# A change to a kernel

A Trainium2 kernel in raw Bass. Each change is traced through the code before it is run; then its result is given, and at the end why.

## The inputs

From the reference program:

~~~python
D_MODEL = 1024
BATCH = 1
SEQ = 512
DEPTH = 1
CHUNK = 64
Q_BLOCK = 128
HEAD_DIM = 64
N_DIFF_HEADS = 4
N_SB_HEADS = 8
DIFF_WIDTH = N_DIFF_HEADS * 2 * HEAD_DIM
SB_WIDTH = N_SB_HEADS * HEAD_DIM
MIX_WIDTH = DIFF_WIDTH + SB_WIDTH
IN_WIDTH = 3 * MIX_WIDTH
D_FF = 4 * D_MODEL
ROPE_THETA = 10000.0
NORM_EPS = 1e-6
N_MOD = 6
DEPTH_2 = 2
N_MIXERS = 2
EXPAND = 2
D_INNER = EXPAND * D_MODEL
CONV_WIDTH = 31
CONV_IN_PROJ = 3 * D_INNER
RET_HEADS = 4
RET_QK_DIM = D_MODEL // RET_HEADS
RET_V_DIM = D_INNER // RET_HEADS
RET_IN_PROJ = 2 * RET_HEADS * RET_QK_DIM + 2 * D_INNER
CHUNK_2 = 128
ROPE_BASE = 10000.0
EPS = 1e-6
N_CONV_LAYERS = (DEPTH_2 + 1) // 2
N_RET_LAYERS = DEPTH_2 // 2
_first_inputs = second_inputs
_narrow_inputs = second_inputs
M_HEADS = 8
M_DQK = 64
M_DV = 128
M_QK = M_HEADS * M_DQK
M_V = M_HEADS * M_DV
M_CONV = 4
S_HEADDIM = 64
S_INNER = D_MODEL
S_HEADS = S_INNER // S_HEADDIM
S_GROUPS = 4
S_STATE = 128
S_CONV = 4
D_FF_3 = 2752
FFN_CONV = 3
def setup_inputs(seed=0):
    out = dict(first_inputs(seed))
    for name, value in second_inputs(seed + 1).items():
        if name != "x":
            out[name + "_2"] = value
    for name, value in third_inputs(seed + 2).items():
        if name != "x":
            out[name + "_3"] = value
    return out
def setup_inputs(seed=0):
    import zlib
    import numpy as np
    out = dict(_drawn_inputs(seed))
    spreads = {}
    factors = {'mix_norm_g': 3.235, 'lambda_q1': 5.858, 'lambda_k2': 8.0, 'diff_subln_g': 4.43}
    for name, (base, spread) in spreads.items():
        noise = np.random.default_rng([zlib.crc32(name.encode()), seed]).standard_normal(out[name].shape)
        drawn = base * np.exp(spread * noise) if base else spread * noise
        out[name] = __import__('jax').numpy.asarray(drawn.astype(out[name].dtype))
    for name, factor in factors.items():
        out[name] = (out[name] * factor).astype(out[name].dtype)
    return out
~~~

## The kernel

This version passes the check below. Parts that the changes do not touch are left out, as marked.

~~~python
import math
from contextlib import ExitStack, contextmanager
import concourse.bass as bass
import numpy as np
from concourse import mybir
F32 = mybir.dt.float32
F32R = mybir.dt.float32r
I32 = mybir.dt.int32
ALU = mybir.AluOpType
ACT = mybir.ActivationFunctionType
AX_X = mybir.AxisListType.X
ds = bass.ds
P = 128
S = 512
NB = S // P
D = 1024
KC = D // P
# ... lines 18 to 32 left out
EXP_AND_LOG = "natural_log_exp_and_others"
def constants():
# ... lines 35 to 44 left out
    sq = {
# ... lines 46 to 70 left out
def _two_pi_parts():
    rest, parts = 2.0 * math.pi, []
# ... lines 73 to 82 left out
def col(st, name, c, rows=P):
# ... lines 84 to 86 left out
def sems(nc, ctx, prefix, names):
    taken = {s.num for s in FINISHED}
    made = []
    for n in names.split():
        s = ctx.enter_context(nc.semaphore(f"{prefix}_{n}"))
        while s.num in taken:
            s = ctx.enter_context(nc.semaphore(f"{prefix}_{n}_instead_of_{s.num}"))
        made.append(s)
    CURRENT.extend(made)
    SEMS_OF.setdefault(id(ctx), []).extend(made)
    return made
class Part:
    def __init__(self, ctx):
        self.ctx, self.programs, self.inner = ctx, {}, []
# ... lines 101 to 110 left out
def meeting(nc, name):
    ctx = ExitStack()
    met, = sems(nc, ctx, name, "met")
# ... lines 114 to 142 left out
        before = meeting(nc, f"{name}{n}")
        for engine in ("sync", "gpsimd"):
# ... lines 145 to 165 left out
def load_parts(nc, st, t):
    ctx = ExitStack()
    (cleared, const_in, rows_in, x_in, turned, params_out, xt_turned, x_out,
     lam_done, c_in, c_act, squares_in, first_rows_in, skip_in) = sems(
# ... lines 170 to 174 left out
    moves, r, st.col0 = [], 0, {}
# ... lines 176 to 178 left out
        st.col0[name] = r
# ... lines 180 to 222 left out
    def _(act):
# ... lines 224 to 233 left out
        for c in range(KC):
            act.wait_ge(xt_turned, c + 1)
            act.activation(st.X[:, c, :], st.PS[:, c % 4, :], ACT.Copy).then_inc(x_out, 1)
# ... lines 237 to 291 left out
    def _(act):
        act.wait_ge(turned, 2)
        act.activation(st.params[:, P:5 * P], st.PS[:, 4, :], ACT.Copy)
        act.activation(st.params[:, 5 * P:n_rows], st.PS[:, 5, 0:tail_rows], ACT.Copy).then_inc(params_out, 1)
# ... lines 296 to 312 left out
def modulation_parts(nc, st, t, c_act, first_turned, norm_sum):
    ctx = ExitStack()
# ... lines 315 to 317 left out
    landed = sems(nc, ctx, "ada", " ".join(f"landed{s}" for s in range(N)))
    free = sems(nc, ctx, "ada", " ".join(f"free{s}" for s in range(N)))
    asked, added, by_pe, later_added, later_summed = sems(
# ... lines 321 to 329 left out
    part, rest, later_v = (Part(c) for c in (ctx, ExitStack(), ExitStack()))
# ... lines 331 to 351 left out
    def _(pe):
        column = lambda n, b: st.PS[:, 6, 2 * n + b:2 * n + b + 1]
        def add_up(k):
            pe.wait_ge(added, k + 1)
# ... lines 356 to 385 left out
    def _(dve):
        dve.wait_ge(c_act, 1)
        for k, n in enumerate(by_dve):
            dve.wait_ge(landed[n % N], 16 * (n // N) + 16)
            accumulate(dve, SLOT(n % N), sums[:, 2 * k, :], sums[:, 2 * k + 1, :])
            dve.drain().then_inc(added, 1)
# ... lines 392 to 399 left out
    @rest.vector
# ... lines 401 to 417 left out
    def sum_later(n0, n1):
        sums_of = Part(ExitStack())
        @sums_of.tensor
        def _(pe):
            pe.wait_ge(later_added, n1)
            for n in range(n0, n1):
                for b in range(2):
                    mm = pe.matmul(st.PS[:, 6, 2 * (first + n) + b:2 * (first + n) + b + 1],
                                   later_sums[:, n, b * P:(b + 1) * P], st.ones[:, 0:1], start=True, stop=True)
# ... lines 427 to 437 left out
    return part, rest, load_later, later_v, later_pe, later_end, first_slot_read
def norm_part(nc, st, name, src, width, eps, gain, shift=None, out=None, split=None, centre=False,
              silu=False, times=None, tmp=None, scratch=None, src_ready=None, banks=(4, 5), banks_free=None):
    ctx = ExitStack()
    n = len(src)
    squared, added, rstd_in, scaled = sems(nc, ctx, name, "squared added rstd scaled")
    total, centred = sems(nc, ctx, name, "total centred") if centre else [None, None]
    silued, timed = sems(nc, ctx, name, "silued timed") if silu else [None] * 2
    hi_in, lo_in = sems(nc, ctx, name, "hi lo") if split else [None, None]
    scratch = st.spare[:, 0:6, :] if scratch is None else scratch
    mean, rstd = (scratch[:, k, :] for k in (4, 5))
    NSQ = 4
    TOTAL, SUMSQ = (st.PS[:, k, :] for k in banks)
    sq = scratch[:, 0:NSQ, :]
# ... lines 452 to 454 left out
    part.out_ready = lambda c: (scaled, c + 1)
    part.ready = lambda k: (lo_in, k + 1)
    @part.tensor
    def _(pe):
        if banks_free:
            pe.wait_ge(*banks_free())
        if centre:
            for c in range(n):
                pe.wait_ge(*src_ready(c))
                mm = pe.matmul(TOTAL, st.ones, src[c], start=(c == 0), stop=(c == n - 1))
            mm.then_inc(total, 1)
        for c in range(n):
            pe.wait_ge(squared, c + 1)
            pe.matmul(SUMSQ, st.ones, sq[:, c % NSQ, :], start=(c == 0), stop=(c == n - 1)).then_inc(added, 1)
    @part.scalar
    def _(act):
        act.drain()
        for c in range(n):
            if centre:
                act.wait_ge(centred, c + 1)
            elif src_ready:
                act.wait_ge(*src_ready(c))
            if c >= NSQ:
                act.wait_ge(added, c - NSQ + 1)
            act.activation(sq[:, c % NSQ, :], src[c], ACT.Square).then_inc(squared, 1)
        act.wait_ge(added, n)
        act.activation(sq[:, 0, :], SUMSQ, ACT.Ln, bias=st.eps_col(eps), scale=1.0 / width)
        act.drain()
        act.activation(rstd, sq[:, 0, :], ACT.Exp, scale=-0.5).then_inc(rstd_in, 1)
        def hi(c):
            if times:
                act.wait_ge(timed, c + 1)
            if shift and not silu and not out:
                act.activation(split[0][c], y[c], ACT.Identity, bias=shift[c]).then_inc(hi_in, 1)
            else:
                act.activation(split[0][c], y[c], ACT.Copy).then_inc(hi_in, 1)
        LAG = 3 if silu else 0
        for c in range(n + LAG):
            if c < n and (silu or split or shift_after):
                act.wait_ge(scaled, c + 1)
# ... lines 495 to 499 left out
            if split and c >= LAG:
                hi(c - LAG)
    @part.vector
    def _(dve):
        dve.drain()
        if centre:
            dve.wait_ge(total, 1)
            dve.tensor_scalar(mean, TOTAL, 1.0 / width, None, ALU.mult)
            dve.drain()
            for c in range(n):
                dve.tensor_tensor(src[c], src[c], mean, ALU.subtract).then_inc(centred, 1)
        dve.wait_ge(rstd_in, 1)
        b_folded = shift and not silu and not out
        def lo(c):
            dve.wait_ge(hi_in, c + 1)
            dve.scalar_tensor_tensor(split[1][c], y[c], shift[c] if b_folded else 0.0,
                                     split[0][c].bitcast(F32), ALU.add, ALU.subtract).then_inc(lo_in, 1)
        MULT, LO = 2, (5 if times else 3)
        dve.drain()
        for c in range(n + LO):
            if c < n:
                dve.scalar_tensor_tensor(y[c], src[c], gain[c], rstd, ALU.mult, ALU.mult).then_inc(scaled, 1)
# ... lines 522 to 524 left out
            if split and c >= LO:
                lo(c - LO)
    return part
def first_norm_parts(nc, st, src, eps, gain, shift, hi, lo, scratch, eps_in):
    ctx = ExitStack()
    squared, added, rstd_in, scaled, hi_in, lo_in = sems(nc, ctx, "n1", "squared added rstd scaled hi lo")
    sums, apply = Part(ctx), Part(ExitStack())
    SUMSQ, rstd = st.PS[:, 5, :], st.PS[:, 5, :]
    y = [st.PS[:, 4, :], st.PS[:, 7, :]]
    def norm_sum(pe, c):
        pe.wait_ge(squared, c + 1)
        pe.matmul(SUMSQ, st.ones, scratch[:, c % 4, :], start=(c == 0), stop=(c == KC - 1)).then_inc(added, 1)
    @sums.scalar
    def _(act):
        act.drain()
        for c in range(KC):
            if c >= 4:
                act.wait_ge(added, c - 3)
            act.activation(scratch[:, c % 4, :], src[c], ACT.Square).then_inc(squared, 1)
        act.wait_ge(added, KC)
        act.wait_ge(*eps_in)
        act.activation(scratch[:, 0, :], SUMSQ, ACT.Ln, bias=st.eps_col(eps), scale=1.0 / D)
        act.drain()
        act.activation(rstd, scratch[:, 0, :], ACT.Exp, scale=-0.5).then_inc(rstd_in, 1)
    @apply.scalar
    def _(act):
        for c in range(KC):
            act.wait_ge(scaled, c + 1)
            act.activation(hi[c], y[c % 2], ACT.Identity, bias=shift[c]).then_inc(hi_in, 1)
    @apply.vector
    def _(dve):
        def low(c):
            dve.wait_ge(hi_in, c + 1)
            dve.scalar_tensor_tensor(lo[c], y[c % 2], shift[c], hi[c].bitcast(F32),
                                     ALU.add, ALU.subtract).then_inc(lo_in, 1)
        dve.wait_ge(rstd_in, 1)
        dve.drain()
        for c in range(KC + 2):
# ... lines 563 to 565 left out
            if c < KC:
                dve.scalar_tensor_tensor(y[c % 2], src[c], gain[c], rstd, ALU.mult, ALU.mult).then_inc(scaled, 1)
    return sums, apply, norm_sum, lambda k: (lo_in, k + 1)
class EarlyNorm:
    def __init__(self, nc, st, name, src_seg, eps, gain, split, shift=None, inner=None, scratch=19):
        self.nc, self.st, self.src, self.eps, self.gain, self.split = nc, st, src_seg, eps, gain, split
        self.shift, self.inner = shift, inner
        self.ctx = ExitStack()
        (self.raw_hi, self.raw_lo, self.squared, self.added, self.total, self.rstd_in, self.made, self.hi_in,
         self.lo_in) = sems(
            nc, self.ctx, name, "raw_hi raw_lo squared added total rstd made hi lo")
        self.shift_total, self.last_total = (1, 2) if shift else (None, 1)
        self.first_made = KC + 1
        if inner:
            self.mixed, self.gained, self.rescaled = sems(nc, self.ctx, name, "mixed gained rescaled")
# ... lines 581 to 585 left out
        self.sq = [[A[:, scratch + 2 + 2 * k + j, :] for j in range(2)] for k in range(n)]
# ... lines 587 to 589 left out
        self.rstd = st.PS[:, 6, :]
        self.scales = [1.0] if not inner else [None, 1.0]
        src_seg.after = self.after_tile
# ... lines 593 to 595 left out
    def ready(self, k):
        return self.lo_in, k + 1
    def halves_of_squares(self, c):
        if c == 0:
            return self.acc
        if c >= 6:
            return [q[c - 6] for q in self.sq]
        return [self.st.PS[:, 4 + c % 2, :]] if not self.inner else [self.st.PS[:, 4 + k, :] for k in range(2)]
    def scalar(self, act):
        st, X = self.st, self.st.X
        def squares(c):
            act.wait_ge(*self.src.result_ready(c))
            if not self.inner and 3 <= c < 6:
                act.wait_ge(self.added, c - 2)
            if self.inner and 2 <= c < 6:
                act.wait_ge(self.added, c - 1)
            for k, out in enumerate(self.halves_of_squares(c)):
                ins = act.activation(out, X[:, c, :], ACT.Square,
                                     scale=self.inner[0][c] if self.inner and k == 0 else D ** -0.5)
            ins.then_inc(self.squared, 1)
        def raw(c):
            act.activation(self.RH[c], X[:, c, :], ACT.Copy, scale=self.gain[c]).then_inc(self.raw_hi, 1)
        act.preload_act_table_set(EXP_AND_LOG)
# ... lines 619 to 625 left out
        act.wait_ge(self.total, self.last_total)
# ... lines 627 to 633 left out
        act.activation(self.rstd, self.acc[0], ACT.Exp, scale=-0.5).then_inc(self.rstd_in, 1)
        act.activation(self.wide, self.acc[0], ACT.Exp, scale=-0.5).then_inc(self.rstd_in, 1)
        if self.inner:
            act.activation(self.inner[2], self.acc[1], ACT.Exp, scale=-0.5).then_inc(self.rstd_in, 1)
        for c in range(8):
            act.wait_ge(self.made, c + 1)
            y = st.PS[:, 4 + c % 2, :]
            if self.shift:
                act.activation(self.split[0][c], y, ACT.Identity, bias=self.shift[c]).then_inc(self.hi_in, 1)
            else:
                act.activation(self.split[0][c], y, ACT.Copy).then_inc(self.hi_in, 1)
        for c in range(8 * bool(self.inner)):
            act.activation(X[:, c, :], X[:, c, :], ACT.Copy, scale=self.inner[3][c]).then_inc(self.gained, 1)
    def raw_low(self, dve, c):
        dve.wait_ge(self.raw_hi, c + 1)
        dve.scalar_tensor_tensor(self.RL[c], self.st.X[:, c, :], self.gain[c], self.RH[c].bitcast(F32),
                                 ALU.mult, ALU.subtract).then_inc(self.raw_lo, 1)
    def after_tile(self, dve, i, p):
        for c in (4 * i + 2 * p, 4 * i + 2 * p + 1):
# ... lines 653 to 655 left out
            if c:
                dve.wait_ge(self.squared, c + 1)
# ... lines 658 to 660 left out
                ins.then_inc(self.added, 1)
    def vector(self, dve):
        st, X = self.st, self.st.X
# ... lines 664 to 666 left out
        if self.inner:
            e = self.inner[1]
            dve.wait_ge(self.total, self.last_total)
            dve.tensor_scalar(self.sq[1][0], self.sums[1], e, None, ALU.add)
            dve.tensor_scalar(self.acc[1], self.sums[1], e, None, ALU.add).then_inc(self.mixed, 1)
            dve.drain()
            dve.scalar_tensor_tensor(self.acc[0], self.sq[1][0], self.eps, self.sums[0],
                                     ALU.mult, ALU.add).then_inc(self.mixed, 1)
        dve.wait_ge(self.rstd_in, 1)
        def low(c):
            dve.wait_ge(self.hi_in, c + 1)
            dve.scalar_tensor_tensor(self.split[1][c], st.PS[:, 4 + c % 2, :], self.shift[c] if self.shift else 0.0,
                                     self.split[0][c].bitcast(F32), ALU.add, ALU.subtract).then_inc(self.lo_in, 1)
        for c in range(9):
            if c >= 2:
                low(c - 2)
                dve.drain()
            if c < 8:
                dve.scalar_tensor_tensor(st.PS[:, 4 + c % 2, :], X[:, c, :], self.gain[c], self.rstd,
                                         ALU.mult, ALU.mult).then_inc(self.made, 1)
        low(7)
    def tensor_shift(self, pe, wh, wl):
        if not self.shift:
            return
        vec, out = self.st.vec, self.st.PS[:, 7, :]
        for b in range(2):
            for k in range(KC):
                for n, w in enumerate((wh, wl)):
                    mm = pe.matmul(out[:, 2 * b:2 * b + 2], w[:, k, b * P:(b + 1) * P], vec[:, k, :],
                                   start=(k == 0 and n == 0), stop=(k == KC - 1 and n == 1))
        mm.then_inc(self.total, 1)
    def tensor_sums(self, pe):
        pe.wait_ge(self.added, 5)
        pe.wait_ge(self.squared, 8)
        for out, a, q in zip(self.sums, self.acc, self.sq):
            for n, x in enumerate((a, q[0], q[1])):
                mm = pe.matmul(out, self.st.ones, x, start=(n == 0), stop=(n == 2))
        mm.then_inc(self.total, 1)
    def take(self, dve, acc):
        st = self.st
        dve.wait_ge(self.rstd_in, 2)
        wide = self.wide.rearrange("p (o n) -> p o n", o=1).to_broadcast([P, 2, S])
        dve.tensor_tensor(self.first, acc, wide, ALU.mult)
        if self.shift:
            dve.wait_ge(self.total, self.shift_total)
            v = st.vec_sum
            dve.tensor_copy(v[:, 0:4], st.PS[:, 7, 0:4])
            dve.drain()
            parts = v[:, 0:4].rearrange("p (b n) -> p b n", n=2)
            dve.tensor_tensor(v[:, 4:6], parts[:, :, 0], parts[:, :, 1], ALU.add)
            dve.drain()
            for b in range(2):
                dve.tensor_scalar(self.first[:, b, :], self.first[:, b, :], v[:, 4 + b:5 + b], None, ALU.add)
# ... lines 720 to 734 stand in the diff
        scratch = st.spare if scratch is None else scratch
        spare = lambda k: scratch[:, k, :]
        bank = lambda k: st.PS[:, k, :]
        self.acc, self.rest, self.rest_sq = spare(0), spare(1), spare(2)
        self.sq = [spare(k) for k in ((3, 4, 5, 6, 12, 13, 14, 15) if pre else range(3, 11))]
        self.own = [spare(7), spare(9), spare(8), spare(9), spare(8), spare(9), spare(10), spare(11)]
        self.TOTAL, self.SUMSQ, self.REST = bank(4), bank(5), bank(7)
        self.pivot = self.offset = bank(6)
        self.square_mean = bank(4)
# ... lines 744 to 750 stand in the diff
        self.part.tensor(self.tensor)
        if split:
            self.beside = lambda pool, i, p: self.second_half(pool) if isinstance(i, int) and (i, p) == (0, 0) else None
        else:
            self.part.gpsimd(self.second_half)
    def ready(self, k):
        return self.lo_in, k + 1
    def after_tile(self, dve, i, p):
        X = self.st.X
        for c in (4 * i + 2 * p, 4 * i + 2 * p + 1):
            if not 1 <= c < self.EARLY:
                continue
            dve.drain()
            if self.pre:
                dve.wait_ge(self.gained, c + 1)
                dve.tensor_tensor(self.own[0], self.own[0], self.own[c], ALU.add)
            dve.tensor_tensor(self.acc, X[:, 0, :] if c == 1 else self.acc, X[:, c, :],
                              ALU.add).then_inc(self.added, 1)
        if (i, p) == (1, 0):
            dve.wait_ge(self.pivot_in, 1)
            for c in range(self.EARLY):
                dve.tensor_tensor(X[:, c, :], X[:, c, :], self.pivot, ALU.subtract).then_inc(self.centred, 1)
    def within_tile(self, pe, i, p, k):
        if (i, p) != (1, 1):
            return
        if k == self.sums_at:
# ... lines 777 to 804 stand in the diff
        if not self.pre:
            act.preload_act_table_set(EXP_AND_LOG)
        def own(c):
            act.wait_ge(*self.src.result_ready(c))
            if 3 <= c < 6:
                act.wait_ge(self.added, c - 2)
            act.activation(self.own[c], X[:, c, :], ACT.Square, scale=self.weight)
            act.drain()
            act.activation(X[:, c, :], X[:, c, :], ACT.Copy, scale=self.pre[0][c]).then_inc(self.gained, 1)
        def square(c):
            act.wait_ge(self.centred, c + 1)
            act.activation(self.sq[c], X[:, c, :], ACT.Square).then_inc(self.squared, 1)
        for c in range(self.EARLY if self.pre else 0):
            own(c)
        act.wait_ge(self.total, 1)
        act.activation(self.pivot, self.TOTAL, ACT.Copy, scale=1.0 / (self.EARLY * P)).then_inc(self.pivot_in, 1)
        for c in range(self.EARLY):
            square(c)
        for c in (6, 7) if self.pre else ():
# ... lines 824 to 829 stand in the diff
        act.activation(self.rstd, self.sq[0], ACT.Exp, scale=-0.5).then_inc(self.rstd_in, 1)
        if not self.split:
            for c in range(KC):
                act.wait_ge(self.scaled, c + 1)
                act.activation(X[:, c, :], X[:, c, :], ACT.Identity, bias=self.bias[c]).then_inc(self.hi_in, 1)
            return
        for c in range(KC):
            act.wait_ge(self.scaled, c + 1)
            act.activation(self.split[0][c], X[:, c, :], ACT.Identity, bias=self.bias[c]).then_inc(self.hi_in, 1)
        for c in range(KC):
            act.wait_ge(self.lo_in, c + 1)
# ... lines 841 to 847 stand in the diff
    def vector(self, dve):
        X = self.st.X
        dve.drain()
        for c in (6, 7):
            if self.pre:
# ... lines 853 to 867 stand in the diff
        dve.drain()
        def low(c):
            dve.wait_ge(self.hi_in, c + 1)
            dve.scalar_tensor_tensor(self.split[1][c], X[:, c, :], self.bias[c], self.split[0][c].bitcast(F32),
                                     ALU.add, ALU.subtract).then_inc(self.lo_in, 1)
        LAG = 1
        for c in range(KC + LAG):
            if c < KC:
                if c >= self.HALF:
                    dve.wait_ge(self.taken_off, c - self.HALF + 1)
                dve.scalar_tensor_tensor(X[:, c, :], X[:, c, :], self.gain[c], self.rstd,
                                         ALU.mult, ALU.mult).then_inc(self.scaled, 1)
            if c >= LAG and self.split:
                low(c - LAG)
def vector_halves(st, dve, columns):
    dve.tensor_copy(st.vec[:, :, 0], columns)
    dve.drain()
    dve.tensor_tensor(st.vec[:, :, 1], columns, st.vec[:, :, 0].bitcast(F32), ALU.subtract)
def split_part(nc, st, name, src, hi, lo):
    ctx = ExitStack()
    made, hi_in, lo_in = sems(nc, ctx, name, "made hi lo")
    part = Part(ctx)
    part.ready = lambda k: (lo_in, k + 1)
    @part.scalar
    def _(act):
        act.wait_ge(made, 1)
        for c in range(len(src)):
            act.activation(hi[c], src[c], ACT.Copy).then_inc(hi_in, 1)
    @part.vector
    def _(dve):
        dve.drain().then_inc(made, 1)
        for c in range(len(src)):
            dve.wait_ge(hi_in, c + 1)
            dve.tensor_tensor(lo[c], src[c], hi[c].bitcast(F32), ALU.subtract).then_inc(lo_in, 1)
    return part
class Phase:
    def __init__(self, col0, act=None, dve=None, order=None, takes=None, more=None, act_more=None, halves=None):
        self.col0, self.act, self.dve, self.more, self.act_more = col0, act, dve, more, act_more
        self.halves = halves
        self.order = order or ("act+dve" if act and dve else "act" if act else "dve")
        self.takes = takes
        self.stages = self.order in ("act+dve", "dve+act", "gate")
class Seg:
    def __init__(self, w, rhs, rounds, phases, stride=2 * TW, mode="features", row0=0, rows=D, width=TW, ready=None, pieces=None):
        self.w, self.rhs, self.rounds, self.phases, self.mode = w, rhs, rounds, phases, mode
        self.row0, self.rows, self.stride, self.width, self.ready = row0, rows, stride, width, ready
        self.k_order, self.pieces = None, pieces
        self.made_by = self.beside = self.beside_load = self.after = self.early = self.within = None
        self.among = False
        for p, ph in enumerate(phases):
# ... lines 918 to 965 left out
def weights_sems(nc, name):
    ctx = ExitStack()
    return ctx, sems(nc, ctx, name, "landed0 landed1 acc_free0 acc_free1 split_done multiplied staged posted "
                                    "taken asked made rounded")
def weights_part(st, ctx, weight_sems, steps):
# ... lines 971 to 993 left out
        before = sum((g.base + q) % 2 == slot for q in range(p))
# ... lines 995 to 1005 left out
    def among_products(pe, g, j, ks):
# ... lines 1007 to 1012 left out
        hi, lo = g.rhs
        wh, wl = st.Wh[:, slot], st.Wl[:, slot]
        blocks = [(b, min(P, g.width - b * P)) for b in range(2) if g.width > b * P]
        for k in ks:
            for b, m in blocks:
                for n, (w, x) in enumerate(((wh, hi), (wh, lo), (wl, hi))):
# ... lines 1019 to 1062 left out
    def _(dve):
        def seg(g):
# ... lines 1065 to 1069 left out
            for t, turn, slot, i, p in seg_tiles(dve, g):
# ... lines 1071 to 1082 left out
                if ph.halves:
                    ins.then_inc(made, 1)
                    hi, lo = (h[:, ds(i * 4 + 2 * p, 2), :] for h in ph.halves)
                    dve.wait_ge(rounded, g.made_at(i, p))
                    ins = dve.tensor_tensor(lo, st.stage[:, p, :, :], hi.bitcast(F32), ALU.subtract)
# ... lines 1088 to 1095 left out
    def _(pool):
        pool.nop().then_inc(split_done, SLOTS)
        def seg(g):
            full, rem = divmod(g.rows, P)
            parts = [(P, slice(0, full))] + ([(rem, slice(full, full + 1))] if rem else [])
            for t, turn, slot, i, p in seg_tiles(pool, g, peel=g.beside is not None):
# ... lines 1102 to 1108 left out
                for rows, k0, k1 in [(P, k, min(k + 2, full)) for k in range(0, full, 2)] + \
                        ([(rem, full, full + 1)] if rem else []):
                    k = slice(k0, k1)
                    ins = pool.tensor_tensor(st.Wl[0:rows, slot, k, 0:g.width],
                                             st.raw_slot(slot)[0:rows, k, 0:g.width],
                                             st.Wh[0:rows, slot, k, 0:g.width].bitcast(F32), ALU.subtract)
# ... lines 1115 to 1121 left out
    def _(pe):
        def seg(g):
            parts = kparts(g)
            for t, turn, slot, i, p in seg_tiles(pe, g):
# ... lines 1126 to 1129 left out
                hi, lo = g.rhs
# ... lines 1131 to 1139 left out
                for k, rows, b, m in order:
                    if g.within and b == 0:
                        g.within(pe, i, p, k)
# ... lines 1143 to 1148 left out
                    for n, (w, x) in enumerate(((wh, hi), (wh, lo), (wl, hi))):
# ... lines 1150 to 1152 left out
                        else:
                            out = acc[0:m, b, :]
                            lhs, rhs = w[0:rows, k, b * P:b * P + m], x[0:rows, k, :]
                            if early:
                                rhs = (early.RH if x is hi else early.RL)[k]
# ... lines 1158 to 1162 left out
    def _(act):
        for s in range(SLOTS):
            act.nop().then_inc(freed[s], 1)
        def round_stage(g, ph, i, p):
            act.wait_ge(made, g.made_at(i, p))
            act.activation(ph.halves[0][:, ds(i * 4 + 2 * p, 2), :], st.stage[:, p, :, :],
                           ACT.Copy).then_inc(rounded, 1)
# ... lines 1170 to 1198 left out
def to_chunks(st, c0, func=ACT.Copy, scale=1.0, step=4):
# ... lines 1200 to 1202 left out
def to_tokens(view):
    def act(e, acc, i, p):
        return e.activation(view[:, :, ds(i * (2 * TW) + p * TW, TW)],
                            acc.rearrange("p b (h n) -> p (b h) n", h=2), ACT.Copy)
# ... lines 1207 to 1215 left out
def add_to_x(st, gate=None, x_scale=1.0):
# ... lines 1217 to 1228 left out
def rope_parts(nc, st, t, tables_free, groups=((0, 4, 1), (5, 2, 6), (3, 7))):
    ctx = ExitStack()
    tables_in, rotated, by_sin, done = sems(nc, ctx, "rope", "tables_in rotated by_sin done")
# ... lines 1232 to 1241 left out
    def group(chunks_of):
        part = Part(ExitStack())
        @part.tensor
        def _(pe):
            for c in chunks_of:
# ... lines 1247 to 1249 left out
                pe.matmul(ROTATED(c), st.sq["rot"], st.A[:, c, :], start=True, stop=True).then_inc(rotated, 1)
# ... lines 1251 to 1263 left out
def attention_part(nc, st, rope_done, hi, lo):
    ctx = ExitStack()
    (scored, maxed, exped, weighted, turned, wt_copied, summed, squared, ss_in, rstd_in, head_out) = sems(
        nc, ctx, "diff", "scored maxed exped weighted turned wt_copied summed squared ss rstd head_out")
    z_in, logged, sp_in, joined, suffixed, a_in, pv_done, pair_out, opened, hi_in, lo_in = sems(
        nc, ctx, "stick", "z logged softplus joined suffixed a pv pair_out opened hi lo")
    later_of, first_of = (lambda h: 2 * h + 1), (lambda h: 2 * h + 2)
    DH, SH, scale = DIFF_W // P, 8, 64 ** -0.5
# ... lines 1272 to 1294 left out
    def _(pe):
# ... lines 1296 to 1305 left out
        def turn(n):
# ... lines 1307 to 1310 left out
            if qb == 1 and h:
                pe.wait_ge(rstd_in, h)
# ... lines 1313 to 1315 left out
        def weigh(n):
            h, qb = divmod(n, NB)
            pe.wait_ge(wt_copied, n + 1)
            if qb == 0 and h:
                pe.wait_ge(squared, h)
# ... lines 1321 to 1323 left out
            if qb == NB - 1:
                mm.then_inc(summed, 1)
        def square_sum(h):
            pe.wait_ge(squared, h + 1)
            pe.wait_ge(wt_copied, min(NB * h + NB + 1, last))
            pe.matmul(TURNED, st.ones, SQ, start=True, stop=True).then_inc(ss_in, 1)
# ... lines 1330 to 1402 left out
    def _(act):
# ... lines 1404 to 1429 left out
        def copy_pair(c):
            act.wait_ge(pv_done, 2 * c + 2)
            act.activation(st.A[:, 12 + c, :], S_OUT, ACT.Copy).then_inc(pair_out, 1)
# ... lines 1433 to 1441 left out
        def copy_wt(n):
            act.wait_ge(turned, n + 1)
            w = (n % NB + 1) * P
            act.activation(WT(n)[:, 0:w], TURNED[:, 0:w], ACT.Copy).then_inc(wt_copied, 1)
        def head_square(h):
            act.wait_ge(summed, h + 1)
            act.activation(SQ, D_OUT, ACT.Square)
            act.activation(st.A[:, h, :], D_OUT, ACT.Copy)
            act.drain().then_inc(squared, 1)
        def head_rstd(h):
# ... lines 1452 to 1456 left out
            act.activation(RSTD, LN, ACT.Exp, scale=-0.5).then_inc(rstd_in, 1)
        def high(c):
            if c < DH:
                act.wait_ge(head_out, c + 1)
            act.activation(hi[c], RESULT[c], ACT.Copy).then_inc(hi_in, 1)
# ... lines 1462 to 1490 left out
    def _(dve):
# ... lines 1492 to 1530 left out
        def head_norm(h):
            dve.wait_ge(rstd_in, h + 1)
            dve.scalar_tensor_tensor(st.A[:, h, :], st.A[:, h, :], st.subln, RSTD,
                                     ALU.mult, ALU.mult).then_inc(head_out, 1)
        def low(c):
            dve.wait_ge(hi_in, SPLIT.index(c) + 1)
            dve.tensor_tensor(lo[c], RESULT[c], hi[c].bitcast(F32), ALU.subtract).then_inc(lo_in, 1)
# ... lines 1538 to 1566 left out
def rotary_parts(nc, st, t, memory_free, chunk_ready):
    ctx = ExitStack()
    pos_in, angled, sine = sems(nc, ctx, "rotary", "pos angled sine")
# ... lines 1570 to 1581 left out
        act.activation(half_sin, ang, ACT.Sin, scale=0.5).then_inc(sine, 1)
# ... lines 1583 to 1616 left out
def retention_part(nc, st, t):
    ctx = ExitStack()
    decay_in, scored, decayed, pv_done, copied, squared, added, ss_in, rstd_in, normed = sems(
# ... lines 1620 to 1630 left out
    def _(pe):
# ... lines 1632 to 1647 left out
        def square_sum(h):
            pe.wait_ge(added, 3 * (h + 1))
            if h:
                pe.wait_ge(rstd_in, h)
            pe.matmul(st.PS[:, 6, :], st.ones, SUM(h), start=True, stop=True).then_inc(ss_in, 1)
# ... lines 1653 to 1663 left out
    def _(act):
        act.preload_act_table_set(EXP_AND_LOG)
        def rstd(h):
# ... lines 1667 to 1669 left out
            act.activation(SUM(h), SUM(h), ACT.Exp, scale=-0.5).then_inc(rstd_in, 1)
        for h in range(RET_HEADS):
            if h >= 2:
                act.wait_ge(normed, 4 * (h - 1))
            for e in range(4):
                act.wait_ge(pv_done, NB * h + e + 1)
                if e and 3 * h + e > 2:
                    act.wait_ge(added, 3 * h + e - 2)
                act.activation(SQ(h, e), st.PS[:, 2 + e, :], ACT.Square).then_inc(squared, 1)
                act.activation(O(h, e), st.PS[:, 2 + e, :], ACT.Copy).then_inc(copied, 1)
# ... lines 1680 to 1683 left out
    def _(dve):
# ... lines 1685 to 1692 left out
        def add(h, e):
            dve.wait_ge(squared, NB * h + e + 1)
            dve.tensor_tensor(SUM(h), SUM(h), SQ(h, e), ALU.add)
            dve.drain().then_inc(added, 1)
        def norm(h):
            dve.wait_ge(rstd_in, h + 1)
# ... lines 1699 to 1728 left out
def gates_parts(nc, st, rows_ready):
    ctx = ExitStack()
    biased, logged, scanned, turned, m_ready, floor_in = sems(nc, ctx, "gates", "biased logged scanned turned m floor")
    hs = slice(0, M_HEADS)
    g_i, g_f, t1, t2, F, negM, floor, one = (st.A[hs, c, :] for c in range(24, 32))
    part, rest = Part(ctx), Part(ExitStack())
    @part.vector
    def _(dve):
# ... lines 1737 to 1746 left out
        dve.tensor_tensor(g_i, g_i, F, ALU.subtract).then_inc(scanned, 1)
# ... lines 1748 to 1770 left out
        act.activation(t1, t1, ACT.Exp, scale=-1.0)
# ... lines 1772 to 1774 left out
        act.activation(floor, t2, ACT.Exp, scale=-1.0).then_inc(floor_in, 1)
# ... lines 1776 to 1785 left out
def mlstm_part(nc, st, beside, rows_beside):
    ctx = ExitStack()
    (scored, spread, exped, weighted, pv_done, kept, squared, measured, rstd_in, scaled, turned, head_out) = sems(
# ... lines 1789 to 1804 left out
    def _(pe):
# ... lines 1806 to 1828 left out
        def turn(h):
            pe.wait_ge(scaled, h + 1)
# ... lines 1831 to 1864 left out
    def _(act):
        def squares(h):
            act.wait_ge(kept, h + 1)
            if h >= 2:
                act.wait_ge(squared, h - 1)
# ... lines 1870 to 1872 left out
            ins.then_inc(squared, 1)
        def rstd(g):
# ... lines 1875 to 1877 left out
            act.activation(group(R, g), group(LN, g), ACT.Exp, scale=-0.5).then_inc(rstd_in, 1)
# ... lines 1879 to 1908 left out
    def _(dve):
# ... lines 1910 to 1915 left out
        def measure(g):
            dve.wait_ge(squared, GROUP * (g + 1))
# ... lines 1918 to 1923 left out
        def scale(h):
            dve.wait_ge(rstd_in, h // GROUP + 1)
# ... lines 1926 to 1928 left out
            ins.then_inc(scaled, 1)
# ... lines 1930 to 1962 left out
def steps_parts(nc, st, rows_ready):
    ctx = ExitStack()
    biased, logged, rate_in, dt_in, summed, ended, decayed, turned, free, cols_in = sems(
# ... lines 1966 to 1968 left out
    t1, one, dt, a, total, grown, left = (st.A[hs, c, :] for c in range(1, 8))
    part, rest = Part(ctx), Part(ExitStack())
    rest.cols_in = cols_in
    @part.vector
    def _(dve):
# ... lines 1974 to 1989 left out
        dve.drain().then_inc(summed, 1)
# ... lines 1991 to 2005 left out
    def _(act):
# ... lines 2007 to 2012 left out
        act.activation(t1, t1, ACT.Exp, scale=-1.0)
        act.drain()
        act.activation(t1, t1, ACT.Ln, bias=1.0).then_inc(logged, 1)
        act.wait_ge(summed, 1)
# ... lines 2017 to 2021 left out
    def _(pe):
        pe.wait_ge(dt_in, 1)
        pe.wait_ge(summed, 1)
# ... lines 2025 to 2031 left out
def mamba_inputs_part(nc, st, name, first, x_ready, banks_free):
    ctx = ExitStack()
    turned, scaled = sems(nc, ctx, name, "turned scaled")
# ... lines 2035 to 2047 left out
    def _(dve):
        for c in range(first, first + 4):
            dve.wait_ge(turned, c - first + 1)
            dve.tensor_tensor(XT[:, :, c * P:(c + 1) * P].rearrange("p b (r n) -> p b r n", r=2),
                              st.PS[:, 4 + c % 4, :].rearrange("p (b r n) -> p b r n", b=NB, r=2),
                              dt[:, :, 2 * c:2 * c + 2].unsqueeze(3).to_broadcast([P, NB, 2, 64]),
                              ALU.mult).then_inc(scaled, 1)
    return part
def mamba_parts(nc, st, b_ready, x_done):
    ctx = ExitStack()
    (bt_in, bt_kept, end_in, dec_in, cb_in, kept, xd_in, s_in, state_in, spread, exped, weighted, pv_done, crossed,
     joined, turned, out_in) = sems(
# ... lines 2060 to 2100 left out
    def _(act):
        for b in range(NC):
            act.wait_ge(bt_in, b + 1)
            act.activation(BT[b], st.PS[:, 4 + b, :], ACT.Copy).then_inc(bt_kept, 1)
        act.wait_ge(end_in, 1)
        act.activation(st.spare[:, 9, 192:256], st.PS[:, 7, 0:64], ACT.Copy).then_inc(dec_in, 1)
# ... lines 2107 to 2183 left out
    def _(act):
        act.wait_ge(s_in, 1)
        act.activation(STATE[0], S_NEW, ACT.Copy).then_inc(state_in, 1)
# ... lines 2187 to 2249 left out
def group_norm_parts(nc, st, src, gain, hi, lo, src_ready):
    ctx = ExitStack()
    squared, ss_in, rstd_in, scaled, hi_in, done = sems(nc, ctx, "gn", "squared ss rstd scaled hi done")
# ... lines 2253 to 2256 left out
    def _(act):
        for c in range(8):
            act.wait_ge(*src_ready(c))
            act.activation(SQ(c), src[c], ACT.Square).then_inc(squared, 1)
# ... lines 2261 to 2290 left out
    ctx = ExitStack()
# ... lines 2292 to 2340 left out
def param(st, name, c, m=P):
    return st.params[0:m, ds(c + st.col0[name], 1)]
def conv_tiles(st, w, rhs, n, col0, dst, name, bias, taps, first=0):
# ... lines 2344 to 2352 left out
def conv_module_steps(nc, st, w, rhs, rescale):
    ctx = ExitStack()
    products, half_in, begun, gate_free, pool_done, going, summed = sems(
# ... lines 2356 to 2444 left out
def conv_norm_parts(nc, st, name, src, eps, gain, shift, times, split, conv_in):
    ctx = ExitStack()
    (pivot_in, early_summed, rest_read, rest_summed, centred_p, centred_v, squared, added, var_in, rstd_in, scaled,
     silued, timed, hi_in, lo_in) = sems(
# ... lines 2449 to 2451 left out
    EARLY, BY_POOL, HALF, RING = 10, 10, 8, 5
# ... lines 2453 to 2455 left out
    TOTAL, SUMSQ, REST = st.PS[:, 0, :], st.PS[:, 1, :], st.PS[:, 2, :]
    pivot, logs = st.spare[:, 7, :], st.spare[:, 12, :]
    pivot_v, offset, rstd, square_mean = (st.PS[:, k, :] for k in range(3, 7))
    rest, rest_sq = st.spare[:, 14, :], st.spare[:, 13, :]
# ... lines 2460 to 2464 left out
    def _(pe):
# ... lines 2466 to 2475 left out
        def square(k):
            pe.wait_ge(squared, k + 1)
            pe.matmul(SUMSQ, st.ones, ring[k % RING], start=(k == 0), stop=(k == n - 1)).then_inc(added, 1)
# ... lines 2479 to 2491 left out
    def _(act):
        act.drain()
        act.wait_ge(early_summed, 1)
        act.activation(pivot, TOTAL, ACT.Copy, scale=1.0 / (EARLY * P)).then_inc(pivot_in, 1)
        act.activation(pivot_v, TOTAL, ACT.Copy, scale=1.0 / (EARLY * P)).then_inc(pivot_in, 1)
# ... lines 2497 to 2508 left out
        act.activation(rstd, logs, ACT.Exp, scale=-0.5).then_inc(rstd_in, 1)
# ... lines 2510 to 2512 left out
        def hi(c):
# ... lines 2514 to 2642 left out
def program(nc, t, out):
    ctx = ExitStack()
    st = Store()
# ... lines 2646 to 2649 left out
    with ctx:
        base = -(-nc.sbuf_base // 32) * 32
        st.Bh, st.Bl = sb("Bh", [P, KC, S], F32R), sb("Bl", [P, KC, S], F32R)
        st.spare = nc.alloc_sbuf_tensor_at("spare", [P, 2 * KC, S], F32, offset=base)
        assert nc.sbuf_base >= base + 2 * KC * S * 4
        st.X = sb("X", [P, KC, S])
        early = -(-nc.sbuf_base // 32) * 32
        st.A = sb("A", [P, 32, S])
        st.early = nc.alloc_sbuf_tensor_at("early", [P, 2 * KC, S], F32R, offset=early)
        assert nc.sbuf_base == early + 32 * S * 4
        st.raw = sb("raw", [P, 8, S])
        st.Wh, st.Wl = sb("Wh", [P, SLOTS, KC, TW], F32R), sb("Wl", [P, SLOTS, KC, TW], F32R)
        st.Hh, st.Hl = sb("Hh", [P, KC, S], F32R), sb("Hl", [P, KC, S], F32R)
        st.params = sb("params", [P, 8 * P])
        st.squares = sb("squares", [P, len(CONST_SQ), P])
        st.round_sq = sb("round_sq", [P, 3, P], F32R)
        st.ident_r, st.causal_neg_r, st.strict_neg_r = (st.round_sq[:, k, :] for k in range(3))
        st.small = sb("small", [P, 16])
        st.cols = sb("cols", [P, 128])
        mod = sb("mod", [P, 64])
        st.heads = sb("heads", [16, 8])
        st.skip = sb("skip", [P, 8])
        st.inv_freq = sb("inv_freq", [P, 1])
        misc = sb("misc", [P, 8])
        st.extra = sb("extra", [P, 2, S])
        st.vec = sb("vec", [P, KC, 2], F32R)
        st.vec_sum = sb("vec_sum", [P, 8])
        st.gain_3_4 = sb("gain_3_4", [P, 2 * KC])
        st.PS = ctx.enter_context(nc.psum_tensor("PS", [P, 8, S], F32))
        st.mod, st.gain = mod[:, 0:48], mod[:, 48:64]
        st.neg_lam, st.subln = misc[:, 0:1], misc[:, 1:2]
        st.eps = {1e-6: misc[:, 2:3], 1e-5: misc[:, 3:4], 1e-5 * 1e-6: misc[:, 4:5]}
        st.eps_col = lambda e: st.eps[e]
        st.sq = {n: st.squares[:, k, :] for k, n in enumerate(CONST_SQ)}
        st.ident, st.ones = st.sq["ident"], st.sq["ones"]
        st.raw_slot = lambda s: st.raw[:, 4 * s:4 * s + 4, :].rearrange("p c (h n) -> p (c h) n", h=2)
        st.stage = st.A[:, 28:32, :].rearrange("p (s b) n -> p s b n", s=2)
        A = lambda a, n: chunks(st.A, a, n)
        X = chunks(st.X, 0, KC)
        H, B = (st.Hh, st.Hl), (st.Bh, st.Bl)
        halves = lambda pair: (chunks(pair[0], 0, KC), chunks(pair[1], 0, KC))
        both = (chunks(st.Hh, 0, 8) + chunks(st.Bh, 0, 8), chunks(st.Hl, 0, 8) + chunks(st.Bl, 0, 8))
# ... lines 2692 to 2695 left out
        def first_steps():
# ... lines 2697 to 2706 left out
            sq = tiles(w_in, H, 2, 1536, act=to_chunks(st, 12, scale=0.125))
# ... lines 2708 to 2787 left out
        def third_steps():
# ... lines 2789 to 2793 left out
            def to_parts(e, acc, i, p):
# ... lines 2795 to 2797 left out
                hi = st.Bh[:, ds(i * 4 + 2 * p, 2), :]
# ... lines 2799 to 2810 left out
            norm7_8 = CentredNorm(nc, st, "n78", out1, 1e-5, pcols("in_ln_g_3", 8), pcols("in_ln_b_3", 8), halves(H),
                                  pre=(pcols("final_norm_2", 8), 1e-6))
# ... lines 2813 to 2904 left out
~~~

## The check

Each version is built for the chip and then run in the instruction-level simulator with its race detector on. The run must end, and the outputs must be finite and agree with the reference within bounds. A version can fail by a data race, a semaphore race, a deadlock, NaN or inf, wrong values, a read of memory that it has not written, or a refusal by the build. The simulator fills memory that was never written with NaN and refuses most reads of bytes that still belong to an earlier tile.

## Change 1, to the kernel above

~~~diff
--- before.py
+++ after.py
@@ -720,15 +720,16 @@
         dve.drain().then_inc(self.made, 1)
         return self.first
 class CentredNorm:
-    EARLY, HALF = 6, 4
+    EARLY, HALF, SQUARES = 6, 4, (0, 2, 4, 6, 7)
     def __init__(self, nc, st, name, src_seg, eps, gain, bias, split=None, pre=None, scratch=None):
         self.st, self.src, self.gain, self.bias, self.split, self.pre = st, src_seg, gain, bias, split, pre
         self.eps = eps * pre[1] if pre else eps
         self.ctx = ExitStack()
-        (self.added, self.total, self.pivot_in, self.centred, self.squared, self.rest_summed, self.offset_in,
-         self.summed, self.var_in, self.rstd_in, self.taken_off, self.scaled, self.hi_in, self.lo_in) = sems(
-            nc, self.ctx, name, "added total pivot centred squared rest_summed offset summed var rstd taken_off "
-                                "scaled hi lo")
+        (self.added, self.total, self.pivot_in, self.centred, self.squared, self.paired, self.rest_summed,
+         self.rest_in, self.offset_in, self.rest_sq_in, self.summed, self.var_in, self.rstd_in, self.taken_off,
+         self.scaled, self.hi_in, self.lo_in) = sems(
+            nc, self.ctx, name, "added total pivot centred squared paired rest_summed rest offset rest_sq summed "
+                                "var rstd taken_off scaled hi lo")
         if pre:
             self.gained, = sems(nc, self.ctx, name, "gained")
             self.weight = eps ** 0.5
@@ -744,7 +745,7 @@
         self.rstd = bank(7) if split else spare(11)
         src_seg.after = self.after_tile
         src_seg.within = self.within_tile
-        self.sums_at, self.squares_at, self.squares_within = (5, None, 0) if pre else (3, 7, 3)
+        self.sums_at, self.squares_at, self.squares_within = (5, None, 0) if pre else (3, 7, 1)
         self.part = Part(self.ctx)
         self.part.scalar(self.scalar)
         self.part.vector(self.vector)
@@ -777,28 +778,32 @@
             pe.wait_ge(self.added, self.EARLY - 1)
             pe.matmul(self.TOTAL, self.st.ones, self.acc, start=True, stop=True).then_inc(self.total, 1)
         if k == self.squares_at:
-            for c in range(self.squares_within):
-                self.square(pe, c)
-    def square(self, pe, c):
-        pe.wait_ge(self.squared, c + 1)
-        pe.matmul(self.SUMSQ, self.st.ones, self.sq[c], start=(c == 0 and not self.pre),
+            for n in range(self.squares_within):
+                self.square(pe, n)
+    def square(self, pe, n):
+        c = self.SQUARES[n]
+        if c < self.EARLY:
+            pe.wait_ge(self.paired, n + 1)
+        else:
+            pe.wait_ge(self.squared, c + 1)
+        pe.matmul(self.SUMSQ, self.st.ones, self.sq[c], start=(n == 0 and not self.pre),
                   stop=(c == KC - 1)).then_inc(self.summed, 1)
     def tensor(self, pe):
         X, ones = self.st.X, self.st.ones
         within = self.squares_within if self.src.rows > 7 * P else 0
         if self.pre:
             pe.matmul(self.SUMSQ, ones, self.own[0], start=True, stop=False)
-        for c in range(within, self.EARLY):
-            self.square(pe, c)
+        for n in range(within, 3):
+            self.square(pe, n)
+        for c in (6, 7) if self.pre else ():
+            pe.wait_ge(self.gained, c + 1)
+            pe.matmul(self.SUMSQ, ones, self.own[c], start=False, stop=False)
         for c in (6, 7):
             pe.wait_ge(self.centred, c + 1)
             mm = pe.matmul(self.REST, ones, X[:, c, :], start=(c == 6), stop=(c == 7))
         mm.then_inc(self.rest_summed, 1)
-        if self.pre:
-            for k in (6, 7):
-                pe.matmul(self.SUMSQ, ones, self.own[k], start=False, stop=False)
-        for c in (6, 7):
-            self.square(pe, c)
+        for n in (3, 4):
+            self.square(pe, n)
     def scalar(self, act):
         st, X = self.st, self.st.X
         act.drain()
@@ -824,6 +829,11 @@
             own(c)
         for c in (6, 7):
             square(c)
+        if self.pre:
+            act.preload_act_table_set(EXP_AND_LOG)
+        act.wait_ge(self.rest_summed, 1)
+        act.activation(self.rest_sq, self.REST, ACT.Square, scale=1.0 / D).then_inc(self.rest_sq_in, 1)
+        act.activation(self.offset, self.REST, ACT.Copy, scale=1.0 / D).then_inc(self.offset_in, 1)
         act.wait_ge(self.var_in, 1)
         act.activation(self.sq[0], self.square_mean, ACT.Ln, bias=st.eps_col(self.eps))
         act.drain()
@@ -841,7 +851,10 @@
             act.activation(X[:, c, :], X[:, c, :], ACT.Identity, bias=self.bias[c])
     def second_half(self, pool):
         X = self.st.X
-        pool.wait_ge(self.offset_in, 1)
+        for c in range(0, self.EARLY, 2):
+            pool.wait_ge(self.squared, c + 2)
+            pool.tensor_tensor(self.sq[c], self.sq[c], self.sq[c + 1], ALU.add).then_inc(self.paired, 1)
+        pool.wait_ge(self.rest_in, 1)
         pool.wait_ge(self.squared, KC)
         for c in range(self.HALF, KC):
             pool.tensor_tensor(X[:, c, :], X[:, c, :], self.rest, ALU.subtract).then_inc(self.taken_off, 1)
@@ -853,15 +866,13 @@
                 dve.wait_ge(self.gained, c + 1)
             dve.tensor_tensor(X[:, c, :], X[:, c, :], self.pivot, ALU.subtract).then_inc(self.centred, 1)
         dve.wait_ge(self.rest_summed, 1)
-        dve.tensor_scalar(self.rest, self.REST, 1.0 / D, None, ALU.mult)
-        dve.drain()
-        dve.tensor_tensor(self.rest_sq, self.rest, self.rest, ALU.mult)
-        dve.tensor_copy(self.offset, self.rest).then_inc(self.offset_in, 1)
-        dve.drain()
-        dve.wait_ge(self.summed, KC)
+        dve.tensor_scalar(self.rest, self.REST, 1.0 / D, None, ALU.mult).then_inc(self.rest_in, 1)
+        dve.wait_ge(self.rest_sq_in, 1)
+        dve.wait_ge(self.summed, len(self.SQUARES))
         dve.scalar_tensor_tensor(self.square_mean, self.SUMSQ, 1.0 / D, self.rest_sq, ALU.mult, ALU.max)
         dve.drain()
         dve.tensor_tensor(self.square_mean, self.square_mean, self.rest_sq, ALU.subtract).then_inc(self.var_in, 1)
+        dve.wait_ge(self.offset_in, 1)
         for c in range(self.HALF):
             dve.tensor_tensor(X[:, c, :], X[:, c, :], self.offset, ALU.subtract)
         dve.wait_ge(self.rstd_in, 1)
~~~

### Trace

**Step 1. The hunks.**
1. `SQUARES = (0, 2, 4, 6, 7)` is added, with semaphores `paired`, `rest_in` and `rest_sq_in`.
2. `squares_within` goes from 3 to 1 without `pre`.
3. `square(pe, n)` now indexes `SQUARES`. `tensor` runs n = 0..2, then own 6 and 7 behind `gained`, then REST (bank 7), then n = 3, 4.
4. `scalar` gains a table preload for `pre`. It also gains two ACT reads of `self.REST`: one writes `rest_sq` (scratch 2), the other writes `offset` (bank 6).
5. `second_half` on Pool gains three pair sums, and its `offset_in` wait becomes `rest_in`.
6. `vector` loses the `rest_sq` multiply, the `offset` copy and two drains. It now waits `rest_sq_in`, `summed` 5 and `offset_in`.

**Step 2. Pair sums and counts.** Pool runs c = 0, 2, 4. It waits `squared` 2, 4, 6, adds sq[1] into sq[0], sq[3] into sq[2] and sq[5] into sq[4], and raises `paired` to 1, 2, 3. ACT raises `squared` once per chunk in the order 0..7, so each count names finished squares. PE at n = 0, 1, 2 waits `paired` 1, 2, 3. At n = 3 and 4 it takes c = 6 and 7 with `squared` 7 and 8. That makes five increments of `summed`, which matches `len(self.SQUARES)`. All eight squares enter the sum exactly once. `start` is n == 0 without `pre`; `stop` is c == 7.

The three Pool adds are independent and elementwise on the same partitions. The Trainium skill's GPSIMD page warns about Pool instructions that read partitions another core wrote; these adds have no such dependence. The operands are SBUF fp32, so Pool may take them.

**Step 3. Does the in-tile wait on Pool deadlock?** Without `pre`, PE in tile (1,1) at k = 7 waits `paired` 1. That needs `squared` 2, then `centred` 2, then `pivot_in`, then `total`. `total` is raised by PE at k = 3 of the same tile, which is earlier on its queue. DVE raises `added` to 5 after tile (1,0), also before.

Pool must reach `second_half`. Without `split` it is Pool's own part. With `split` it is called by `beside` at integer (0,0). There the preceding weight split would use the slot other than that of (1,1), since `raw` has room for two slots of four chunks. The lines around `beside` are left out. Nothing printed makes Pool wait for the end of PE's tile (1,1), so no cycle is shown.

**Step 4. The `pre` order.** With `pre`, `squares_within` is 0. PE starts SUMSQ from own[0] with start=True, adds n = 0..2, then waits `gained` 7 and 8 before own[6] and own[7]. In `own(c)`, the Square into own[c] is followed by `act.drain()` and then by the Copy that increments `gained`. A count of 7 therefore means own[6] is written. ACT produces those after the six early squares and needs nothing from PE beyond the finished source tile. REST in bank 7 has its own start at c == 6, so SUMSQ in bank 5 keeps its bits. With `pre` the sq slots are scratch 3-6 and 12-15, and own[0], own[6], own[7] are 7, 10 and 11, so they do not overlap.

**Step 5. `rest` and Pool's subtraction.** DVE writes `rest` (scratch 1) and increments `rest_in` on that instruction. Pool waits `rest_in` 1 and `squared` 8 before rewriting X[4..7]. PE's reads of X[6] and X[7] precede `rest_summed`, which precedes `rest_in`. The squares' reads precede `squared` 8. The removed drains protected DVE's own reads of `rest`, and no such read remains on DVE.

**Step 6. `rest_sq`, `offset`, variance.** ACT computes (REST/D)² into scratch 2, and DVE waits `rest_sq_in` before `ALU.max`. The value equals the old product. ACT writes `offset` into bank 6, where `pivot` lived. DVE's last pivot reads (c = 6, 7) raise `centred`, which PE waits for before `rest_summed`, so that overwrite is ordered. DVE waits `offset_in` before its four subtractions. SUMSQ has one reader, DVE, after `summed` 5. ACT's Ln over sq[0] follows `var_in`, hence PE's read. The added preload precedes Square and Copy, and the Trainium skill's ScalarE page says copy-like functions sit in every set. A Square placement is not needed from it, because a load is put before every activation that needs one.

**Step 7. Who reads bank 7 after `rest_summed`?** Before the change only DVE did: `dve.tensor_scalar(self.rest, self.REST, 1.0 / D, None, ALU.mult)`. Now ACT also executes `act.wait_ge(self.rest_summed, 1)` and then two activations with `self.REST` as input. DVE's gate is the same `dve.wait_ge(self.rest_summed, 1)`.

Is there an edge between them? ACT does not wait `rest_in`; only Pool does. DVE waits `rest_sq_in` only after it has issued its read. So ACT's first read and DVE's read are released by the same increment, with no order between them, and both span all 128 partitions and 512 columns of bank 7. ACT's second read can overlap as well.

Could earlier work keep them apart? ACT's previous work is the square of c = 7 and DVE's is the `centred` subtraction of c = 7. ACT may arrive later, but no semaphore states it.

The Trainium skill's PSUM page says any two of TensorE, ScalarE and VectorE on one bank and quadrant collide. It includes a ScalarE read against a VectorE read, and says colliding readers mostly get wrong data. The check counts a PSUM bank conflict among data races.

**Step 8. Other uses of bank 7.** With `split`, `rstd` is bank 7. ACT writes it after `var_in`, which DVE raises after its REST read, so that write is ordered. The conflict is confined to the REST reads.

**Step 9. Weighing.** Arithmetic, counts, scratch reuse and the printed part of the Pool path hold. The unresolved place is the pair of reads of bank 7 released by one `rest_summed`. It exists in every instance of this norm, on every schedule as a missing order. The remaining doubt is whether the detector reports two reads of one bank; if it looks only for pairs with a write, the version should pass. The forecast is a PSUM bank conflict between ACT and DVE on REST.

Verdict before the run: it fails with a data race (chance of passing: 42 in 100).

### Result

The version failed with a data race.

~~~text
PsumBankConflict: PSUM bank conflict (core 0): Activation READ(PS) and the earlier DVE READ(PS) both use PSUM bank 7, partitions 0-31, and nothing orders them: the earlier instruction is DVE instruction #1280 and engine Activation is only synchronized with DVE instructions through #1279.
Prior Instruction I-14753 : DVE TensorScalarPtr wait:S[n78_rest_summed]>=1 out=[dt.float32@spare_49_set+512:[[8192, 128], [1, 512]]] in=[dt.float32@PS_set+3584:[[4096, 128], [1, 512]], 0.0009765625] op0=AluOpType.mult reverse0=False op1=AluOpType.bypass reverse1=False apply_transpose=False is_tensor_scalar_addr=False is_scalar_tensor_tensor=False is_tensor_tensor_scan=False negate_second_output=False  update:S[n78_rest]++1
Current Instruction I-11562 : ACT Activation wait:S[n78_rest_summed]>=1 out=[dt.float32@spare_49_set+1024:[[8192, 128], [1, 512]]] in=[dt.float32@PS_set+3584:[[4096, 128], [1, 512]], 0, 0.0009765625, 0] func=ActivationFunctionType.Square  update:S[n78_rest_sq]++1
~~~

## Trying a fix

Step 7 found this fault: DVE #1280, which raises `n78_rest`, and ACT's Square, which raises `n78_rest_sq`, both read bank 7 on `n78_rest_summed`; Activation's order stops at #1279. Waiting on `rest_in` orders both ACT reads after DVE's without holding DVE back.

~~~diff
--- before.py
+++ after.py
@@ -832,5 +832,5 @@
         if self.pre:
             act.preload_act_table_set(EXP_AND_LOG)
-        act.wait_ge(self.rest_summed, 1)
+        act.wait_ge(self.rest_in, 1)
         act.activation(self.rest_sq, self.REST, ACT.Square, scale=1.0 / D).then_inc(self.rest_sq_in, 1)
         act.activation(self.offset, self.REST, ACT.Copy, scale=1.0 / D).then_inc(self.offset_in, 1)
~~~

The increment of `rest_in` sits on DVE's read itself, so both ACT reads follow it, and PE's writes to REST remain ordered through DVE. DVE needs nothing from these ACT reads before raising `rest_in`, so no cycle arises, and one increment satisfies both ACT and Pool. The remaining risk is a fault that the first stop hid, chiefly the in-tile wait for `paired` in a norm without `pre`, whose Pool placement rests on left-out lines. Chance of passing: 78 in 100.

The patched version passed the check.

The run bears out that ordering ACT's reads after DVE's cures the conflict in the simulator; the patched version was not run on a chip. "Without holding DVE back" holds for DVE's read of REST alone: DVE later waits for `rest_sq_in` and `offset_in`, which now come from reads behind its own. Given up is the unordered start of ACT's reads; the product for `rest_sq` and the copy into `offset` stay off DVE's queue, which keeps its multiply of REST by `1.0 / D`.

## Why change 1 failed

The deciding rule, from the Trainium skill's PSUM page, is that two engines may not access one bank and quadrant unordered, even for two reads. Before the change DVE alone read REST, and it derived `rest_sq` and `offset` from the SBUF copy `rest`.

Results on a chip could be harmed: the page measured ScalarE-read with VectorE-read collisions on trn2, with mostly wrong data for the readers when the accesses overlap in time. This kernel on a chip: not run.

The trace in hindsight. The verdict was right, and by the true cause. Step 7 decided it. The result settles the doubt of step 9, whether the detector reports two reads of one bank: it does.

Step 5 is false in saying that the removed drains protected DVE's own reads of `rest`: the first did, but the second stood before `dve.scalar_tensor_tensor(self.square_mean, ...)` and guarded DVE's read of `rest_sq`. The wait on `rest_sq_in` now orders that read, so the slip did not touch the verdict.

The close of step 3 rested on left-out lines around `beside`. The patched version keeps the same Pool waits and passed, so no deadlock lay there in the simulator. No second fault showed.

To carry over. When a change lets a second engine read a PSUM bank that another engine reads, look for a chain of waits that orders the two readers, since unordered reads of one bank and quadrant by two engines are a conflict too.
